# A change to a kernel

A Trainium2 kernel in raw Bass. Each change is traced through the code before it is run; then its result is given, and at the end why.

## The inputs

From the reference program:

~~~python
D_MODEL = 1024
BATCH = 1
SEQ = 1024
DEPTH = 1
MEM_LEN = 256
HEAD_DIM = 64
D_MIX = D_MODEL
W_CONV = D_MIX // 4
W_RWKV = D_MIX // 4
W_GMLP = D_MIX // 4
W_NSA = D_MIX - W_CONV - W_RWKV - W_GMLP
N_CONV_GROUPS = W_CONV // HEAD_DIM
N_RWKV_HEADS = W_RWKV // HEAD_DIM
N_GMLP_HEADS = W_GMLP // HEAD_DIM
N_NSA_HEADS = W_NSA // HEAD_DIM
CONV_WIDTH = 31
LORA_W = 64
LORA_A = 64
LORA_V = 32
LORA_G = 128
RWKV_COLS = 3 * W_RWKV + LORA_W + LORA_A + LORA_G
RWKV_SIZES = (W_RWKV, W_RWKV, W_RWKV, LORA_W, LORA_A, LORA_G)
GMLP_CHUNK = 128
CMP_LEN = 32
CMP_STRIDE = 16
CMP_HIDDEN = 256
SEL_LEN = 64
SEL_TOPN = 16
WINDOW = 512
Q_BLOCK = 128
ROPE_THETA = 10000.0
N_MEM_HEADS = 4
MEM_HEAD_DIM = D_MODEL // N_MEM_HEADS
N_EXPERTS = 16
N_EXPERT_GROUPS = 4
TOP_K = 2
D_EXPERT = 512
ALPHA = (2 * DEPTH) ** 0.25
BETA = (8 * DEPTH) ** -0.25
LN_EPS = 1e-5
RWKV_GN_EPS = 64e-5
NEG = -1e30
D_IN = sum(IN_SIZES)
kernel_name = 'hybrid_conv_rwkv7_gmlp_nsa_moe_deepnorm'
~~~

The reference program's inputs, by name, type and shape:

~~~text
x: float32 [1, 1024, 1024]
mem: float32 [1, 256, 1024]
ln_in_g: float32 [1024]
ln_in_b: float32 [1024]
w_in: float32 [1, 1024, 2700]
w_out: float32 [1, 1024, 1024]
conv_w: float32 [1, 31, 256]
conv_b: float32 [1, 256]
conv_gn_g: float32 [1, 256]
conv_gn_b: float32 [1, 256]
rwkv_mu: float32 [1, 1024]
rwkv_w0: float32 [1, 256]
rwkv_w_up: float32 [1, 64, 256]
rwkv_a0: float32 [1, 256]
rwkv_a_up: float32 [1, 64, 256]
rwkv_g_up: float32 [1, 128, 256]
rwkv_k_k: float32 [1, 256]
rwkv_k_a: float32 [1, 256]
rwkv_r_k: float32 [1, 256]
rwkv_gn_g: float32 [1, 256]
rwkv_gn_b: float32 [1, 256]
rwkv_v_down: float32 [0, 1024, 32]
rwkv_v_mu: float32 [0, 32]
rwkv_v0: float32 [0, 256]
rwkv_v_up: float32 [0, 32, 256]
gmlp_ln_g: float32 [1, 256]
gmlp_ln_b: float32 [1, 256]
gmlp_w_s: float32 [1, 4, 128, 128]
gmlp_b_s: float32 [1, 4, 128]
nsa_pe_k: float32 [1, 32, 64]
nsa_w1_k: float32 [1, 2048, 256]
nsa_w2_k: float32 [1, 256, 64]
nsa_pe_v: float32 [1, 32, 64]
nsa_w1_v: float32 [1, 2048, 256]
nsa_w2_v: float32 [1, 256, 64]
ln1_g: float32 [1, 1024]
ln1_b: float32 [1, 1024]
xa_wq: float32 [1, 1024, 1024]
xa_wk: float32 [1, 1024, 1024]
xa_wv: float32 [1, 1024, 1024]
xa_wo: float32 [1, 1024, 1024]
ln2_g: float32 [1, 1024]
ln2_b: float32 [1, 1024]
router_w: float32 [1024, 16]
router_bias: float32 [16]
moe_w_gate: float32 [1, 16, 1024, 512]
moe_w_up: float32 [1, 16, 1024, 512]
moe_w_down: float32 [1, 16, 512, 1024]
ln3_g: float32 [1, 1024]
ln3_b: float32 [1, 1024]
~~~

## The kernel

This version passes the check below. Parts that the changes do not touch are left out, as marked.

~~~python
from contextlib import ExitStack
import numpy as np
import concourse.bass as bass
from concourse import mybir
F32 = mybir.dt.float32
I32 = mybir.dt.int32
U32 = mybir.dt.uint32
ALU = mybir.AluOpType
ACT = mybir.ActivationFunctionType
AX = mybir.AxisListType.X
P = 128
D = 1024
T = 1024
KT = D // P
TT = T // P
HALF = 512
TAPS = 31
HD = 64
# ... lines 19 to 25 left out
CONV_V, CONV_G, RW_R, RW_K, RW_V, RW_LORA, RW_GD, GM_U, NS_Q, NS_KVC, NS_KSW = 0, 2, 4, 6, 8, 10, 11, 12, 14, 16, 17
NPT = 18
NAT_V, NAT_VS, NAT_VW, NAT_GL, NNAT = 0, 256, 320, 384, 396
class Chain:
    def __init__(self, eng, sem, start=0):
        self.eng, self.sem, self.start, self.count = eng, sem, start, 0
# ... lines 32 to 38 left out
def normalise(nc, dve, link, z, stat, var_ready, std_ready, nth, normed):
    for n in range(2):
        link(nc.vector.bn_stats(stat[:, 6 * n:6 * n + 6], z[:, n * HALF:(n + 1) * HALF]))
    nc.vector.bn_aggr(stat[:, 12:14], stat[:, 0:12]).then_inc(var_ready, 1)
    dve.wait_ge(std_ready, nth)
    link(nc.vector.reciprocal(stat[:, 15:16], stat[:, 14:15]))
    nc.vector.tensor_scalar(z, z, stat[:, 12:13], stat[:, 15:16], ALU.subtract, ALU.mult).then_inc(normed, 1)
def gain_bias(nc, pool, z, y, gb, normed, gained, nth, done):
    pool.wait_ge(normed, nth)
    nc.gpsimd.tensor_tensor(z, z, gb[:, 0, :], ALU.mult).then_inc(gained, 1)
    pool.wait_ge(gained, nth)
    nc.gpsimd.tensor_tensor(y, z, gb[:, 1, :], ALU.add).then_inc(done, 1)
def stage_input(nc, A, sem, sb, ps, M, actT, proj, nat):
    with ExitStack() as ctx:
        xin = ctx.enter_context(nc.sbuf_tensor("xin", [P, 2, D], F32))
        xln = ctx.enter_context(nc.sbuf_tensor("xln", [P, 2, D], F32))
        gb = ctx.enter_context(nc.sbuf_tensor("ln_in_gb", [P, 2, D], F32))
        stat = ctx.enter_context(nc.sbuf_tensor("ln_in_stat", [P, 2, 16], F32))
        w_ring = ctx.enter_context(nc.sbuf_tensor("w_ring", [P, 2, KT, P], F32))
        w_nat = ctx.enter_context(nc.sbuf_tensor("w_nat", [P, KT, NNAT], F32))
# ... lines 59 to 61 left out
        gb_in, nat_in, const_in = sem("gb_in"), sem("nat_in"), sem("const_in")
        dve_chain = sem("b1_dve")
        var_ready, std_ready = sem("var_ready"), sem("std_ready")
        normed, gained = sem("x_normed"), sem("x_gained")
        ln_done = sem("ln_done")
        turned = sem("turned")
        actT_ready = sem("actT_ready")
        proj_done = [sem(f"proj_done{j}") for j in range(2)]
# ... lines 70 to 93 stand in the diff
                    sp.wait_ge(proj_done[j], i)
                    sp.dma_start(w_ring[:, j, :, :], A["w_t"][bass.ds(2 * i + j, 1), :, :].rearrange(
                        "o p (k c) -> p (o k) c", k=KT)).then_inc(w_in[j], 16)
        @block.gpsimd
        def _(pool):
            pool.wait_ge(gb_in, 16)
            for t in range(TT):
                j = t % 2
# ... lines 102 to 104 left out
                gain_bias(nc, pool, xin[:, j, :], xln[:, j, :], gb, normed, gained, t + 1, ln_done)
        @block.vector
        def _(dve):
# ... lines 108 to 112 left out
            link(nc.vector.memset(conv_in[:, :, 0:TAPS - 1], 0.0))
            dve.wait_ge(gate_sig, 1)
            dve.wait_ge(cw_in, 16)
            link(nc.vector.tensor_tensor(conv_in[:, :, TAPS - 1:], proj[:, CONV_V:CONV_V + 2, :], proj[:, CONV_G:CONV_G + 2, :], ALU.mult))
            for n in range(TAPS):
                for c in range(2):
                    acc = proj[:, CONV_V + c, :]
                    tap = conv_in[:, c, n:n + T]
                    if n == 0:
                        last = nc.vector.tensor_scalar(acc, tap, cw[:, c, 0:1], cw[:, c, TAPS:TAPS + 1], ALU.mult, ALU.add)
                    else:
                        last = nc.vector.scalar_tensor_tensor(out=acc, in0=tap, scalar=cw[:, c, n:n + 1], in1=acc,
# ... lines 125 to 135 stand in the diff
                    last = nc.vector.scalar_tensor_tensor(out=y[:, c, :], in0=tmp[:, c, :], scalar=mu[:, n + c:n + c + 1],
# ... lines 137 to 142 stand in the diff
            def keep(t):
                act.wait_ge(turned, t + 1)
                nc.scalar.copy(actT[:, :, t * P:(t + 1) * P],
                               ps[:, 4 + 2 * (t % 2):6 + 2 * (t % 2), :].rearrange("p b (k q) -> p (b k) q", q=P)
                               ).then_inc(actT_ready, 1)
                act.dma_start(A["x_dram"][t], xln[:, t % 2, :]).then_inc(x0_out[t % 2], 16)
            for t in range(TT):
                act.wait_ge(var_ready, t + 1)
                nc.scalar.activation(stat[:, t % 2, 14:15], stat[:, t % 2, 13:14], ACT.Sqrt, bias=M.ln_eps).then_inc(std_ready, 1)
# ... lines 152 to 154 left out
            def evacuate(first, end):
                with act.Fori(first, end) as i:
                    for j in range(2):
                        act.wait_ge(proj_done[j], i + 1)
                        nc.scalar.copy(proj[:, bass.ds(2 * i + j, 1), :],
                                       ps[:, 2 * j:2 * j + 2, :].rearrange("p (o b) n -> p o (b n)", o=1)).then_inc(proj_kept[j], 1)
            evacuate(0, 2)
            act.wait_ge(proj_kept[1], 2)
            gate = proj[:, CONV_G:CONV_G + 2, :]
            nc.scalar.activation(gate, gate, ACT.Sigmoid).then_inc(gate_sig, 1)
            evacuate(2, NPT // 2)
# ... lines 166 to 171 stand in the diff
            for j in range(2):
                act.wait_ge(x0_out[j], 16 * (TT // 2))
        @block.tensor
        def _(pe):
            pe.wait_ge(const_in, 16)
            def project(j, n):
                for k in range(KT):
                    mm = nc.tensor.matmul(ps[:, 2 * j + n, :], w_ring[:, j, k, :],
                                          actT[:, k, n * HALF:(n + 1) * HALF], start=k == 0, stop=k == KT - 1)
# ... lines 181 to 193 left out
                        project(j, 0)
            pe.wait_ge(actT_ready, TT)
            for j in range(2):
                project(j, 1).then_inc(proj_done[j], 1)
            with pe.Fori(1, NPT // 2) as i:
                for j in range(2):
                    pe.wait_ge(w_in[j], 16 * i + 16)
# ... lines 201 to 206 stand in the diff
                    pe.wait_ge(nat_kept, t - 3)
                for k in range(KT):
                    mm = nc.tensor.matmul(ps[:, 4 + t % 4, 0:NNAT], actT[:, k, t * P:(t + 1) * P], w_nat[:, k, :],
                                          start=k == 0, stop=k == KT - 1)
                mm.then_inc(nat_done, 1)
def stage_nsa(nc, A, sem, ps, M, actT, proj, nat):
    NC = T // 16 - 1
    SCALE = HD ** -0.5
# ... lines 215 to 228 left out
    with ExitStack() as ctx:
        def sb(name, shape):
            return ctx.enter_context(nc.sbuf_tensor(name, shape, F32))
# ... lines 232 to 234 left out
        w2 = sb("w2", [P, 2, 2, HD])
        hT = sb("cmp_hidden", [P, 2, 2, NC])
        kcT, vc = sb("k_cmp_T", [HD, NC]), sb("v_cmp", [NC, HD])
        cs = sb("cos_sin", [P, 2, T])
        rope_tmp = sb("rope_tmp", [P, 2, HALF])
        q_rope = sb("q_rope", [P, 2, T])
        q_rot, q_raw = sb("q_rot", [P, T]), sb("q_raw", [HD, T])
# ... lines 242 to 245 left out
        probs = {SEL: sb("p_sel", [P, T]), WIN: sb("p_win", [P, 5 * P]), CMP: sb("p_cmp", [P, P])}
        pT = sb("p_turned", [P, 4, 4 * P])
        oacc = sb("nsa_out", [P, TT, NH * HD])
# ... lines 249 to 253 left out
        blk_ready, hid_done, hid_ready, cmp_done, cmp_ready = (sem(n) for n in "blk_ready hid_done hid_ready cmp_done cmp_ready".split())
# ... lines 255 to 257 left out
        scored, maxed, exped, p_turned, pv_done, o_used = (sem(n) for n in "scored maxed exped p_turned pv_done o_used".split())
# ... lines 259 to 262 left out
        block = ctx.enter_context(nc.Block())
        @block.sync
        def _(sp):
# ... lines 266 to 270 left out
            for c in range(2):
                sp.dma_start(A["q_dram"][0, c], proj[:, NS_Q + c, :]).then_inc(q_out, 16)
# ... lines 273 to 276 left out
            qd = A["q_dram"].rearrange("n c (h d) t -> n (c h) d t", d=HD)
            for h in range(NH):
# ... lines 279 to 281 left out
                for b in range(2):
                    sp.dma_start(q_rot[b * HD:(b + 1) * HD, :], qd[1, h]).then_inc(q_in, 16)
# ... lines 284 to 292 left out
        def _(act):
# ... lines 294 to 298 left out
            def exps(u, h):
# ... lines 300 to 304 left out
                nc.scalar.activation(probs[kind][:, 0:n], bank[kind][:, 0:n], ACT.Exp, bias=small[:, 0, u:u + 1],
                                     scale=SCALE, accum_out=small[:, 1, u:u + 1]).then_inc(exped, 1)
            with act.Fori(0, NH) as h:
                exps(0, h)
                exps(1, h)
                for u in range(NU):
                    for g in of_unit[u]:
                        if g % 2:
# ... lines 313 to 316 left out
                            nc.scalar.copy(pT[:, g % 4, 0:n], ps[:, 5 + g % 2, 0:n]).then_inc(kept[1], 1)
# ... lines 318 to 320 left out
        def _(dve):
# ... lines 322 to 324 left out
            by16 = proj[:, NS_KVC, :].rearrange("p (n l) -> p l n", l=16)
# ... lines 326 to 341 left out
            nc.vector.tensor_copy(kcT[:, :], ps[0:HD, 4, 0:NC]).then_inc(cmp_ready, 1)
            dve.wait_ge(cmp_done, 2)
            nc.vector.tensor_copy(vc[:, :], ps[0:NC, 5, 0:HD]).then_inc(cmp_ready, 1)
# ... lines 345 to 388 left out
            for c in range(2):
                dve.wait_ge(o_turned, c + 1)
                nc.vector.tensor_copy(proj[:, NS_Q + c, :], ps[:, 2 * c:2 * c + 2, :].rearrange("p b n -> p (b n)")).then_inc(o_kept, 1)
        @block.tensor
        def _(pe):
# ... lines 394 to 455 left out
            def weigh(u, h):
# ... lines 457 to 459 left out
                o = ps[:, 7, 0:HD]
                for g in of_unit[u]:
                    _, b, m = groups[g]
                    pe.wait_ge(kept[g % 2], h * (NG // 2) + g // 2 + 1)
                    for x in range(m):
                        if kind == CMP:
                            mm = nc.tensor.matmul(o, pT[0:NC, g % 4, 0:P], vc[:, :], start=True, stop=True)
                        else:
                            v = NAT_VS if kind == SEL else NAT_VW
                            mm = nc.tensor.matmul(o, pT[:, g % 4, x * P:(x + 1) * P], nat[:, first + b + x, v:v + HD],
# ... lines 470 to 487 left out
class GroupNorm:
    def __init__(self, nc, sem, name, parts, bank, sq, std, eps):
        self.nc, self.parts, self.bank, self.sq, self.std, self.eps = nc, parts, bank, sq, std, eps
        self.mean_done, self.sq_ready, self.var_done, self.std_ready = (sem(name + n) for n in ("mean", "sq", "var", "std"))
    def means(self, pe, mean64):
        for n in range(4):
            self.nc.tensor.matmul(self.bank[n], mean64, self.parts[n], start=True, stop=True).then_inc(self.mean_done, 1)
        for n in range(4):
            pe.wait_ge(self.sq_ready, n + 1)
            self.nc.tensor.matmul(self.bank[n], mean64, self.sq[n], start=True, stop=True).then_inc(self.var_done, 1)
    def roots(self, act):
        for n in range(4):
            act.wait_ge(self.var_done, n + 1)
            self.nc.scalar.activation(self.std[n], self.bank[n], ACT.Sqrt, bias=self.eps).then_inc(self.std_ready, 1)
    def centre(self, dve, link):
        for n in range(4):
            dve.wait_ge(self.mean_done, n + 1)
            link(self.nc.vector.tensor_tensor(self.parts[n], self.parts[n], self.bank[n], ALU.subtract))
            self.nc.vector.tensor_tensor(self.sq[n], self.parts[n], self.parts[n], ALU.mult).then_inc(self.sq_ready, 1)
    def divide(self, dve, link, n):
        dve.wait_ge(self.std_ready, n + 1)
        link(self.nc.vector.reciprocal(self.std[n], self.std[n]))
        return self.nc.vector.tensor_tensor(self.parts[n], self.parts[n], self.std[n], ALU.mult)
def stage_gmlp(nc, A, sem, ps, M, actT, proj, nat):
    with ExitStack() as ctx:
        def sb(name, shape):
            return ctx.enter_context(nc.sbuf_tensor(name, shape, F32))
        wsT = sb("gmlp_wT", [P, NH, P])
        bs = sb("gmlp_bs", [P, 2, P])
        gb = sb("gmlp_gb", [P, 2, 256])
        st = sb("gmlp_stat", [P, TT, 6])
        mv = sb("gmlp_mv", [P, TT, 4])
        vec = sb("conv_gn", [P, 2, 2])
        tmp = sb("conv_tmp", [P, 2, 4, HALF])
        chain, cst_in = sem("gmlp_dve"), [sem(f"gmlp_cst{n}") for n in range(4)]
        gelu_v, gelu_u, var_ready, std_ready, w_ready, v_ready, mixed, mix_done = (
            sem(n) for n in "gmlp_gelu_v gmlp_gelu_u gmlp_var gmlp_std gmlp_w gmlp_v gmlp_mixed gmlp_done".split())
        c_norm, c_out = sem("conv_norm"), sem("conv_out")
        conv_part = [proj[:, CONV_V + n // 2, n % 2 * HALF:n % 2 * HALF + HALF] for n in range(4)]
        norm = GroupNorm(nc, sem, "conv_", conv_part, [ps[:, 4 + n, :] for n in range(4)], [tmp[:, 0, n, :] for n in range(4)],
                         [tmp[:, 1, n, :] for n in range(4)], M.ln_eps)
        block = ctx.enter_context(nc.Block())
        @block.sync
        def _(sp):
            sp.dma_start(gb[:, :, :], A["gmlp_ln"]).then_inc(cst_in[0], 16)
            sp.dma_start(wsT[:, :, :], A["gmlp_wT"]).then_inc(cst_in[1], 16)
            sp.dma_start(bs[:, :, :], A["gmlp_bs"]).then_inc(cst_in[2], 16)
            sp.dma_start(vec[:, :, :], A["conv_gn"]).then_inc(cst_in[3], 16)
# ... lines 536 to 541 left out
        def _(act):
            v = nat[:, :, 0:256]
            nc.scalar.activation(v, v, ACT.Gelu_apprx_tanh).then_inc(gelu_v, 1)
            u = proj[:, GM_U:GM_U + 2, :]
            nc.scalar.activation(u, u, ACT.Gelu_apprx_tanh).then_inc(gelu_u, 1)
            act.wait_ge(var_ready, TT)
            nc.scalar.activation(mv[:, :, 2], mv[:, :, 1], ACT.Sqrt, bias=M.ln_eps).then_inc(std_ready, 1)
            norm.roots(act)
            act.wait_ge(cst_in[3], 16)
            for n in range(4):
                act.wait_ge(c_norm, n + 1)
                nc.scalar.activation(conv_part[n], conv_part[n], ACT.Silu, scale=vec[:, n // 2, 0:1],
                                     bias=vec[:, n // 2, 1:2]).then_inc(c_out, 1)
        @block.vector
        def _(dve):
# ... lines 557 to 563 left out
            link(nc.vector.reciprocal(mv[:, :, 3], mv[:, :, 2]))
            for t in range(TT):
                last = nc.vector.tensor_scalar(nat[:, t, 0:256], nat[:, t, 0:256], mv[:, t, 0:1], mv[:, t, 3:4],
                                               ALU.subtract, ALU.mult)
                if t == TT - 1:
                    link(last)
            dve.wait_ge(cst_in[0], 16)
            v = nat[:, :, 0:256]
            link(nc.vector.tensor_tensor(v, v, gb[:, 0:1, :].to_broadcast([P, TT, 256]), ALU.mult))
            nc.vector.tensor_tensor(v, v, gb[:, 1:2, :].to_broadcast([P, TT, 256]), ALU.add).then_inc(v_ready, 1)
            for n in range(4):
                norm.divide(dve, link, n).then_inc(c_norm, 1)
            dve.wait_ge(cst_in[2], 16)
            dve.wait_ge(gelu_u, 1)
            for c in range(2):
# ... lines 579 to 585 stand in the diff
        def _(pe):
            norm.means(pe, M.mean64)
            pe.wait_ge(v_ready, 1)
            pe.wait_ge(w_ready, 1)
            for c in range(2):
                for t in range(TT):
                    for h in range(2):
                        mm = nc.tensor.matmul(ps[h * HD:h * HD + HD, 2 * c + t // 4, t % 4 * P:(t % 4 + 1) * P],
                                              nat[:, t, (2 * c + h) * HD:(2 * c + h + 1) * HD], wsT[:, 2 * c + h, :],
                                              start=True, stop=True)
                mm.then_inc(mixed, 1)
def load_halves(sp, w, w_dram, w_in):
    for n in range(2):
        sp.dma_start(w[:, :, n * HALF:(n + 1) * HALF], w_dram[:, :, n * HALF:(n + 1) * HALF]).then_inc(w_in[n], 16)
def stage_out(nc, A, sem, ps, M, tag, lhs, w, w_in, w_dram, ln_dram, res_dram, y_dram, actT):
    with ExitStack() as ctx:
        def sb(name, shape):
            return ctx.enter_context(nc.sbuf_tensor(tag + name, shape, F32))
        def s(name):
            return sem(tag + name)
        gb = sb("gb", [P, 2, D])
# ... lines 607 to 609 left out
        gb_in, res_in = s("gb_in"), [s(f"res_in{j}") for j in range(2)]
        y_out, chain = [s(f"y_out{j}") for j in range(2)], s("chain")
        made, summed, var_ready, std_ready, normed, gained, ln_done, turned, kept = (
            s(n) for n in "made summed var_ready std_ready normed gained ln_done turned kept".split())
        block = ctx.enter_context(nc.Block())
        @block.sync
        def _(sp):
            if w_dram is not None:
                load_halves(sp, w, w_dram, w_in)
            sp.dma_start(gb[:, :, :], ln_dram).then_inc(gb_in, 16)
# ... lines 620 to 624 left out
        def _(act):
            def keep(t):
                act.wait_ge(turned, t + 1)
                nc.scalar.copy(actT[:, :, t * P:(t + 1) * P],
# ... lines 629 to 631 left out
            for t in range(TT):
                act.wait_ge(var_ready, t + 1)
                nc.scalar.activation(stat[:, t % 2, 14:15], stat[:, t % 2, 13:14], ACT.Sqrt, bias=M.ln_eps).then_inc(std_ready, 1)
# ... lines 635 to 654 left out
        def _(pool):
            pool.wait_ge(gb_in, 16)
            for t in range(TT):
# ... lines 658 to 661 left out
                gain_bias(nc, pool, z[:, j, :], yb[:, j, :], gb, normed, gained, t + 1, ln_done)
        @block.tensor
        def _(pe):
# ... lines 665 to 672 left out
            for t in range(TT):
                if t >= 2:
                    pe.wait_ge(summed, t - 1)
                for n in range(2):
                    if t == 0:
                        pe.wait_ge(w_in[n], 16)
                    for k in range(KT):
                        mm = nc.tensor.matmul(ps[:, 2 * (t % 2) + n, :], lhs[k][:, t * P:(t + 1) * P],
                                              w[:, k, n * HALF:(n + 1) * HALF], start=k == 0, stop=k == KT - 1)
# ... lines 682 to 685 left out
def stage_rwkv(nc, A, sem, ps, M, actT, proj):
    C = 64
    NCH = T // C
    LEVELS = 6
    DECAY = -float(np.exp(-0.5))
    with ExitStack() as ctx:
        def sb(name, shape):
            return ctx.enter_context(nc.sbuf_tensor("rk_" + name, shape, F32))
        def s(name):
            return sem("rk_" + name)
        vec = sb("vec", [P, 2, 9])
# ... lines 697 to 699 left out
        lw, cum, ag, tmp = sb("lw", [P, 2, T]), sb("cum", [P, 2, T]), sb("a", [P, 2, T]), sb("tmp", [P, 2, T])
        reset = sb("reset", [P, T])
        w_end = sb("w_end", [P, 2, NCH])
        AR = actT[:, 0:4, :].rearrange("p (q x) t -> p q x t", x=2)
        Bt, Kt = actT[:, 4:6, :], actT[:, 6:8, :]
        R, K, V = proj[:, RW_R:RW_R + 2, :], proj[:, RW_K:RW_K + 2, :], proj[:, RW_V:RW_V + 2, :]
        lora, gd = proj[:, RW_LORA, :], proj[:, RW_GD, :]
        gate, bonus = proj[:, CONV_G:CONV_G + 2, :], proj[:, NS_KVC:NS_KVC + 2, :]
# ... lines 708 to 723 stand in the diff
                nc.gpsimd.tensor_tensor(AR[:, :, 1, :], R, tmp[:, :, :], ALU.mult)
            @block.sync
            def _(sp):
                for n, (dst, name) in enumerate(((vec[:, :, 0:7], "rk_vec"), (up[:, :, :], "rk_up"),
                                                 (cm[:, :, :, :], "rk_masks"))):
                    sp.dma_start(dst, A[name]).then_inc(cst_in[n], 16)
# ... lines 730 to 747 stand in the diff
                nc.scalar.activation(cum[:, :, :], cum[:, :, :], ACT.Exp, scale=-DECAY).then_inc(exp_ready, 1)
                nc.scalar.activation(lw[:, :, :], lw[:, :, :], ACT.Exp, scale=DECAY).then_inc(exp_ready, 1)
            @block.tensor
            def _(pe):
                pe.wait_ge(cst_in[1], 16)
                for n in range(2):
                    rows = slice(n * HD, n * HD + HD)
                    for c in range(2):
                        for b in range(2):
                            mm = nc.tensor.matmul(ps[:, 4 * n + 2 * c + b, :], up[rows, 0, c * P:(c + 1) * P],
                                                  lora[rows, b * HALF:(b + 1) * HALF], start=True, stop=True)
                        mm.then_inc(up_done, 1)
                pe.wait_ge(up_kept, 2)
                for c in range(2):
                    for b in range(2):
# ... lines 763 to 774 stand in the diff
                    mm = nc.tensor.matmul(ps[:, n, :], M.mean64, bonus[:, n // 2, n % 2 * HALF:n % 2 * HALF + HALF],
                                          start=True, stop=True)
                mm.then_inc(bonus_sum, 1)
            @block.vector
            def _(dve):
                link = Chain(dve, chain)
# ... lines 781 to 794 stand in the diff
                link(last)
                dve.sem_inc(a_free, 1)
                link(tt(K, K, tmp[:, :, :], ALU.mult))
                for c in range(2):
                    last = nc.vector.scalar_tensor_tensor(out=bonus[:, c, :], in0=R[:, c, :], scalar=vec[:, c, 4:5],
                                                          in1=K[:, c, :], op0=ALU.mult, op1=ALU.mult)
                last.then_inc(bonus_in, 1)
                dve.wait_ge(set_chain, 1)
                for c in range(2):
                    last = nc.vector.tensor_tensor_scan(cum[:, c, :], reset[:, :], lw[:, c, :], 0.0, ALU.mult, ALU.add)
                link(last)
                tt(lw[:, :, :], cum[:, :, :], lw[:, :, :], ALU.subtract).then_inc(cum_ready, 1)
# ... lines 807 to 812 stand in the diff
                link(nc.vector.scalar_tensor_tensor(out=AR[:, :, 0, :], in0=kk, scalar=-1.0, in1=lw[:, :, :],
                                                    op0=ALU.mult, op1=ALU.mult))
                dve.wait_ge(bk_ready, 1)
                link(tt(Bt, ag[:, :, :], cum[:, :, :], ALU.mult))
        spare = cum[:, :, :].rearrange("p q t -> p (q t)")
        bd4 = sb("bd4", [P, 4, 2, 2, P])
        X, XT = sb("X", [P, 2, 2, P]), sb("XT", [P, 2, 2, 2, P])
        akT = spare[:, 0:4 * P].rearrange("p (x q c) -> p x q c", x=2, q=2)
# ... lines 821 to 826 left out
        Y = sb("Y", [P, 2, 2, 2, P])
# ... lines 828 to 830 left out
        names = "bd scored masked nat nat_kept ak ak_kept yprod yadd sqd sq_kept sqT_kept g1 g1_turned g1T_kept u u_kept o m s_kept".split()
# ... lines 832 to 854 left out
        with nc.Block() as block:
# ... lines 856 to 927 left out
            def _(act):
                def pair(n, r, fresh, old):
# ... lines 930 to 933 left out
                    nc.scalar.copy(flat(Y[:, r])[:, :, 0:C], psv(3, C, 4 * C)).then_inc(nat_kept, 1)
                    nc.scalar.copy(vn[:, r].rearrange("p x q c -> p (x q c)"), ps[:, 6, :]).then_inc(nat_kept, 1)
                    for m in range(2):
                        nc.scalar.copy(bkn[:, r, m].rearrange("p x q c -> p (x q c)"), ps[:, 4 + m, :]).then_inc(nat_kept, 1)
                    for j in range(LEVELS - 1):
                        act.wait_ge(sqd, n * (LEVELS - 1) + j + 1)
                        nc.scalar.copy(X[:, :, :, :].rearrange("p x q c -> p (x q c)"), ps[:, 0, :]).then_inc(sq_kept, 1)
                    act.wait_ge(g1_turned, n + 1)
                    nc.scalar.copy(g1T.rearrange("p x q c -> p (x q c)"), ps[:, 2, :]).then_inc(g1T_kept, 1)
# ... lines 943 to 945 left out
            def _(pe):
# ... lines 947 to 949 left out
                def state_answers(n, x):
# ... lines 951 to 955 left out
                    for q in range(2):
                        last = mm(state_ps(0)[:, q], g1T[:, x, q, :], S[:, q, :])
                    last.then_inc(u_d, 1)
                def outputs(n, r, x):
# ... lines 960 to 963 left out
                    for q in range(2):
                        mm(state_ps(2)[:, q], bkn[:, r, 1, x, q, :], vc[:, r, x, q, :], True, False)
                        last = mm(state_ps(2)[:, q], bkn[:, r, 0, x, q, :], U[:, q, :], False, True)
                    for q in range(2):
                        mm(state_ps(1)[:, q], Sbd[:, q, :], AR[:, q, 1, at], True, False)
                        mm(state_ps(1)[:, q], vn[:, r, x, q, :], rT[:, r, 1, x, q, :], False, False)
                        last = mm(state_ps(1)[:, q], Ubd[:, q, :], rT[:, r, 0, x, q, :], False, True)
                    last.then_inc(m_d, 1)
                def pair(n, r, fresh, old):
                    def level(j):
# ... lines 974 to 979 left out
                        if j < LEVELS - 1:
                            for x, q in both:
                                mm(psv(0, P)[:, 2 * x + q], XT[:, j % 2, x, q, :], X[:, x, q, :])
                                last = mm(psv(1, P)[:, 2 * x + q], X[:, x, q, :], XT[:, j % 2, x, q, :])
                            last.then_inc(sqd, 1)
                        for x, q in both:
                            last = mm(psv(6, P)[:, 2 * x + q], XT[:, j % 2, x, q, :], Y[:, r, x, q, :])
                        last.then_inc(yprod, 1)
                    if fresh:
# ... lines 989 to 995 left out
                        for x, q in both:
                            last = mm(psv(2, P)[:, 2 * x + q], bd4[:, 2, x, q, :], AR[:, q, :, at[x]])
                        last.then_inc(scored, 1)
                        for x, q in both:
                            mm(psv(3, C)[:, 2 * x + q], bd4[:, 3, x, q, :], i2[:, :])
                            mm(psv(3, C, 4 * C)[:, 2 * x + q], bd4[:, 0, x, q, :], i2[:, :])
                            for m, bank in ((1, 4), (2, 5), (3, 6)):
                                last = nc.tensor.transpose(ps[:, bank, (2 * x + q) * P:(2 * x + q + 1) * P], bd4[:, m, x, q, :], M.ident)
                        last.then_inc(natd, 1)
                    if old:
                        state_answers(n - 1, 0)
                    if fresh:
                        pe.wait_ge(masked, 3 * n + 1)
                        pe.wait_ge(nat_kept, 4 * n + 1)
                        for x, q in both:
                            last = mm(psv(3, C)[:, 2 * x + q], akT[:, x, q, :], vc[:, r, x, q, :])
                        last.then_inc(akd, 1)
# ... lines 1013 to 1027 left out
                    if fresh:
                        pe.wait_ge(g1_r, n + 1)
                        for x, q in both:
                            last = nc.tensor.transpose(ps[:, 2, (2 * x + q) * P:(2 * x + q + 1) * P], g1[:, x, q, :], M.ident)
                        last.then_inc(g1_turned, 1)
# ... lines 1033 to 1061 left out
def stage_memory(nc, A, sem, ps, M, actT, oT, wo, wo_in):
    ML = 256
    MH = 256
    SCALE = MH ** -0.5
    with ExitStack() as ctx:
        def sb(name, shape):
            return ctx.enter_context(nc.sbuf_tensor("xa_" + name, shape, F32))
        def s(name):
            return sem("xa_" + name)
# ... lines 1071 to 1097 left out
        def _(act):
            with act.Fori(0, NH) as h:
                act.wait_ge(k_done, h + 1)
                nc.scalar.copy(kT[:, :, :].rearrange("p c n -> p (c n)"), ps[:, 6, :]).then_inc(k_kept, 1)
                act.wait_ge(q_done, 2 * h + 1)
                nc.scalar.copy(qT[:, 0, :], ps[:, 0:2, :].rearrange("p b n -> p (b n)")).then_inc(q_kept, 1)
                def exps(t):
# ... lines 1105 to 1107 left out
                    nc.scalar.activation(probs[:, t % 3, :], ps[:, score_bank[t % 3], 0:ML], ACT.Exp, bias=small[:, t, 1:2],
                                         scale=SCALE, accum_out=small[:, t, 2:3]).then_inc(exped, 1)
# ... lines 1110 to 1122 left out
        def _(dve):
# ... lines 1124 to 1128 left out
            with dve.Fori(0, NH) as h:
# ... lines 1130 to 1133 left out
                def scale(t):
                    dve.wait_ge(exped, h * TT + t + 1)
                    nc.vector.reciprocal(small[:, t, 3:4], small[:, t, 2:3]).then_inc(inv_chain, 1)
# ... lines 1137 to 1211 left out
def stage_route(nc, A, sem, ps, M, actT, slots, gates, bounds, weights):
    NE, NG, EG = 16, 4, 4
    with ExitStack() as ctx:
        def sb(name, shape, dt=F32):
            return ctx.enter_context(nc.sbuf_tensor("rt_" + name, shape, dt))
        def s(name):
            return sem("rt_" + name)
# ... lines 1219 to 1225 left out
        prob, sel, tmp, one1, one2, pos = (sb(n, [P, TT, NE]) for n in "prob sel tmp one1 one2 pos".split())
# ... lines 1227 to 1276 left out
        def _(dve):
# ... lines 1278 to 1301 left out
            for n, (a, b) in enumerate(pairs):
                last = tt(pair[:, n], g[:, :, :, a], g[:, :, :, b], ALU.add)
# ... lines 1304 to 1323 left out
            for n in range(2):
                last = tt(gates[:, n, :], r8[:, 2 + n], r8[:, 5], ALU.mult)
            link(last)
            tt(tmp[:, :, :], one1[:, :, :], one2[:, :, :], ALU.add).then_inc(mine, 1)
# ... lines 1328 to 1349 left out
def stage_experts(nc, A, sem, ps, M, bounds, weights):
    FT = 4
    NE = 16
    with ExitStack() as ctx:
        def sb(name, shape, dt=F32):
            return ctx.enter_context(nc.sbuf_tensor("ex_" + name, shape, dt))
        def s(name):
            return sem("ex_" + name)
# ... lines 1358 to 1390 left out
        def _(act):
            tiles = tiles_of(act)
            act.wait_ge(turned, 1)
            nc.scalar.copy(xT[:, :, :].rearrange("p k n -> p (k n)"), ps[:, 0:2, :].rearrange("p b n -> p (b n)")).then_inc(x_kept, 1)
            with act.Fori(0, tiles) as n:
# ... lines 1396 to 1399 left out
                nc.scalar.copy(xT[:, :, :].rearrange("p k n -> p (k n)"), ps[:, 0:2, :].rearrange("p b n -> p (b n)")).then_inc(x_kept, 1)
# ... lines 1401 to 1447 left out
def stage_combine(nc, A, sem, ps, M, slots, gates):
    with ExitStack() as ctx:
        def sb(name, shape):
            return ctx.enter_context(nc.sbuf_tensor("cb_" + name, shape, F32))
        def s(name):
            return sem("cb_" + name)
        x2, o = sb("x2", [P, 2, D]), sb("o", [P, 2, D])
        ya, yb = sb("ya", [P, 3, D]), sb("yb", [P, 3, D])
        gb, stat = sb("gb", [P, 2, D]), sb("stat", [P, 2, 16])
        gb_in, x_in, o_out = s("gb_in"), *([s(f"{n}{j}") for j in range(2)] for n in "x_in o_out".split())
# ... lines 1458 to 1462 left out
        def _(sp):
            sp.dma_start(gb[:, :, :], A["ln3"]).then_inc(gb_in, 16)
# ... lines 1465 to 1474 left out
        def _(pool):
# ... lines 1476 to 1482 left out
            pool.wait_ge(gb_in, 16)
# ... lines 1484 to 1493 left out
        def _(act):
            def weight(t):
                act.wait_ge(a_in[t % 3], 16 * (t // 3) + 16)
                nc.scalar.activation(ya[:, t % 3, :], ya[:, t % 3, :], ACT.Copy, scale=gates[:, 0, t:t + 1]).then_inc(weighted, 1)
            weight(0)
            for t in range(TT):
# ... lines 1500 to 1502 left out
                nc.scalar.activation(stat[:, t % 2, 14:15], stat[:, t % 2, 13:14], ACT.Sqrt, bias=M.ln_eps).then_inc(std_ready, 1)
# ... lines 1504 to 1515 left out
def build(nc, A):
    with ExitStack() as ctx:
        def sb(name, shape, dt=F32):
            return ctx.enter_context(nc.sbuf_tensor(name, shape, dt))
        used = []
        def sem(name):
            used.append(nc.alloc_semaphore(name=name))
            return used[-1]
# ... lines 1524 to 1535 left out
        ps = ctx.enter_context(nc.psum_tensor("ps", [P, 8, HALF], F32))
        M.const = sb("consts", [P, CONST_W])
        M.ident = M.const[:, 0:P]
        M.ln_eps = M.const[:, 128:129]
        M.gn_eps = M.const[:, 129:130]
        M.mean64 = M.const[:, 130:130 + P]
        actT = sb("actT", [P, KT, T])
        with ExitStack() as mix:
            proj = mix.enter_context(nc.sbuf_tensor("proj", [P, NPT, T], F32))
            nat = mix.enter_context(nc.sbuf_tensor("nat", [P, TT, NNAT], F32))
            stage_input(nc, A, sem, sb, ps, M, actT, proj, nat)
            stage_nsa(nc, A, sem, ps, M, actT, proj, nat)
            retire()
            stage_gmlp(nc, A, sem, ps, M, actT, proj, nat)
            stage_rwkv(nc, A, sem, ps, M, actT, proj)
            retire()
            heads = [proj[:, n, :] for n in (CONV_V, CONV_V + 1, RW_R, RW_R + 1, GM_U, GM_U + 1, NS_Q, NS_Q + 1)]
            w, w_in = mix.enter_context(nc.sbuf_tensor("w_out", [P, KT, D], F32)), [sem(f"w_out_in{n}") for n in range(2)]
            stage_out(nc, A, sem, ps, M, "o1_", heads, w, w_in, A["w_out"], A["ln1"], A["x_dram"], A["x1_dram"], actT)
        with nc.sbuf_tensor("mem_out_T", [P, KT, T], F32) as oT, nc.sbuf_tensor("wo", [P, KT, D], F32) as w:
# ... lines 1556 to 1656 left out
    arrays, A = {}, {}
# ... lines 1658 to 1660 left out
        A[name] = nc.dram_tensor(f"in_{name}", v.shape, mybir.dt.from_np(v.dtype), kind="ExternalInput").ap()
# ... lines 1662 to 1665 left out
~~~

## The check

Each version is built for the chip and then run in the instruction-level simulator with its race detector on. The run must end, and the outputs must be finite and agree with the reference within bounds. A version can fail by a data race, a semaphore race, a deadlock, NaN or inf, wrong values, a read of memory that it has not written, or a refusal by the build. The simulator fills memory that was never written with NaN and refuses most reads of bytes that still belong to an earlier tile.

## Change 1, to the kernel above

~~~diff
--- before.py
+++ after.py
@@ -70,24 +70,29 @@
         proj_kept = [sem(f"proj_kept{j}") for j in range(2)]
         nat_done, nat_kept = sem("nat_done"), sem("nat_kept")
         gate_sig, cw_in = sem("conv_gate_sig"), sem("conv_w_in")
-        mu_in, shifted = sem("mu_in"), sem("shifted")
-        mu = ctx.enter_context(nc.sbuf_tensor("rwkv_mu", [P, 8], F32))
         conv_in = ctx.enter_context(nc.sbuf_tensor("conv_in", [P, 2, TAPS - 1 + T], F32))
         cw = ctx.enter_context(nc.sbuf_tensor("conv_w", [P, 2, TAPS + 1], F32))
+        mu_in, vec_in, shifted = sem("mu_in"), sem("rwkv_vec_in"), sem("shifted")
+        kk_sq, kk_sum, kk_norm = sem("kk_sq"), sem("kk_sum"), sem("kk_norm")
+        mu = ctx.enter_context(nc.sbuf_tensor("rwkv_mu", [P, 8], F32))
+        vec = ctx.enter_context(nc.sbuf_tensor("rwkv_vec", [P, 2, 7], F32))
+        kk, kk_tmp = proj[:, CONV_G:CONV_G + 2, :], conv_in[:, :, 0:T]
         block = ctx.enter_context(nc.Block())
         @block.sync
         def _(sp):
-            sp.dma_start(M.const[:, :], A["consts"]).then_inc(const_in, 16)
-            sp.dma_start(gb[:, :, :], A["ln_in"]).then_inc(gb_in, 16)
-            sp.dma_start(cw[:, :, :], A["conv_w"]).then_inc(cw_in, 16)
-            sp.dma_start(mu[:, :], A["rk_mu"]).then_inc(mu_in, 16)
             for t in range(TT):
                 if t >= 2:
                     sp.wait_ge(ln_done, t - 1)
                 sp.dma_start(xin[:, t % 2, :], A["x"][t]).then_inc(x_in[t % 2], 16)
+                if t == 0:
+                    sp.dma_start(M.const[:, :], A["consts"]).then_inc(const_in, 16)
+                    sp.dma_start(gb[:, :, :], A["ln_in"]).then_inc(gb_in, 16)
                 if t == 1:
                     for j in range(2):
                         sp.dma_start(w_ring[:, j, :, :], A["w_t"][j].rearrange("p (k c) -> p k c", k=KT)).then_inc(w_in[j], 16)
+            sp.dma_start(cw[:, :, :], A["conv_w"]).then_inc(cw_in, 16)
+            sp.dma_start(mu[:, :], A["rk_mu"]).then_inc(mu_in, 16)
+            sp.dma_start(vec[:, :, :], A["rk_vec"]).then_inc(vec_in, 16)
             sp.dma_start(w_nat[:, :, :], A["w_n"]).then_inc(nat_in, 16)
             with sp.Fori(1, NPT // 2) as i:
                 for j in range(2):
@@ -125,11 +130,11 @@
                                                               op0=ALU.mult, op1=ALU.add)
                 link(last)
             dve.wait_ge(mu_in, 16)
-            tmp = conv_in[:, :, 0:T]
+            tmp = kk_tmp
             for n in range(0, 8, 2):
                 y = proj[:, RW_R + n:RW_R + n + 2, :]
                 for j in range(2):
-                    dve.wait_ge(proj_kept[j], (RW_R + n) // 2 + 2)
+                    dve.wait_ge(proj_kept[j], (RW_R + n) // 2 + 1)
                 nc.vector.tensor_tensor(tmp[:, :, 1:T], y[:, :, 0:T - 1], y[:, :, 1:T], ALU.subtract)
                 link(nc.vector.tensor_scalar(tmp[:, :, 0:1], y[:, :, 0:1], -1.0, None, ALU.mult))
                 for c in range(2):
@@ -137,6 +142,15 @@
                                                           in1=y[:, c, :], op0=ALU.mult, op1=ALU.add)
                 link(last)
             dve.sem_inc(shifted, 1)
+            dve.wait_ge(vec_in, 16)
+            for c in range(2):
+                last = nc.vector.tensor_scalar(kk[:, c, :], proj[:, RW_K + c, :], vec[:, c, 2:3], None, ALU.mult)
+            link(last)
+            nc.vector.tensor_tensor(tmp, kk, kk, ALU.mult).then_inc(kk_sq, 1)
+            dve.wait_ge(kk_norm, 1)
+            link(nc.vector.tensor_scalar(tmp, tmp, 1e-12, None, ALU.max))
+            link(nc.vector.reciprocal(tmp, tmp))
+            link(nc.vector.tensor_tensor(kk, kk, tmp, ALU.mult))
         @block.scalar
         def _(act):
             act.wait_ge(const_in, 16)
@@ -166,6 +180,9 @@
             act.wait_ge(shifted, 1)
             nc.scalar.activation(proj[0:HD, RW_LORA, :], proj[0:HD, RW_LORA, :], ACT.Tanh)
             nc.scalar.activation(proj[:, RW_GD, :], proj[:, RW_GD, :], ACT.Sigmoid)
+            act.wait_ge(kk_sum, 1)
+            nc.scalar.activation(kk_tmp, ps[:, 0:4, :].rearrange("p (c b) n -> p c (b n)", c=2), ACT.Sqrt,
+                                 scale=float(HD)).then_inc(kk_norm, 1)
             for t in range(TT):
                 act.wait_ge(nat_done, t + 1)
                 nc.scalar.copy(nat[:, t, :], ps[:, 4 + t % 4, 0:NNAT]).then_inc(nat_kept, 1)
@@ -201,6 +218,13 @@
                     pe.wait_ge(proj_kept[j], i)
                     project(j, 0)
                     project(j, 1).then_inc(proj_done[j], 1)
+            pe.wait_ge(kk_sq, 1)
+            for j in range(2):
+                pe.wait_ge(proj_kept[j], NPT // 2)
+            for n in range(4):
+                mm = nc.tensor.matmul(ps[:, n, :], M.mean64, kk_tmp[:, n // 2, n % 2 * HALF:n % 2 * HALF + HALF],
+                                      start=True, stop=True)
+            mm.then_inc(kk_sum, 1)
             pe.wait_ge(nat_in, 16)
             for t in range(TT):
                 if t >= 4:
@@ -579,7 +603,7 @@
                 dve.wait_ge(mixed, c + 1)
                 m = ps[:, 2 * c:2 * c + 2, :].rearrange("p b (t n) -> p (b t) n", n=P)
                 u = proj[:, GM_U + c, :].rearrange("p (t n) -> p t n", n=P)
-                x = proj[:, CONV_G + c, :].rearrange("p (t n) -> p t n", n=P)
+                x = tmp[:, 0, 2 * c:2 * c + 2, :].rearrange("p b n -> p (b n)").rearrange("p (t n) -> p t n", n=P)
                 link(nc.vector.tensor_tensor(x, m, bs[:, c:c + 1, :].to_broadcast([P, TT, P]), ALU.add))
                 nc.vector.tensor_tensor(u, u, x, ALU.mult).then_inc(mix_done, 1)
         @block.tensor
@@ -708,16 +732,16 @@
         kk = Bt
         i2_in, set_chain, o_kept = s("i2_in"), s("set_chain"), s("o_kept")
         cst_in, chain = [s(f"cst{n}") for n in range(3)], s("dve")
-        set_one, a_free, bk_ready = (s(n) for n in "set_one a_free bk_ready".split())
+        set_one, a_free, bk_ready, kk_kept = (s(n) for n in "set_one a_free bk_ready kk_kept".split())
         up_done, up_kept, gate_done, gate_kept = (s(n) for n in "up_done up_kept gate_done gate_kept".split())
-        sq_ready, sum_done, norm_ready, bonus_in, bonus_sum, cum_ready, exp_ready = (
-            s(n) for n in "sq_ready sum_done norm_ready bonus_in bonus_sum cum_ready exp_ready".split())
+        bonus_in, bonus_sum, cum_ready, exp_ready = (s(n) for n in "bonus_in bonus_sum cum_ready exp_ready".split())
         with nc.Block() as block:
             @block.gpsimd
             def _(pool):
                 nc.gpsimd.memset(reset[:, :], 1.0).then_inc(set_one, 1)
                 pool.wait_ge(set_one, 1)
                 nc.gpsimd.memset(reset[:, :].rearrange("p (c t) -> p c t", t=C)[:, :, 0:1], 0.0).then_inc(set_chain, 1)
+                pool.wait_ge(kk_kept, 1)
                 pool.wait_ge(a_free, 1)
                 nc.gpsimd.tensor_tensor(ag[:, :, :], kk, ag[:, :, :], ALU.mult).then_inc(bk_ready, 1)
                 pool.wait_ge(exp_ready, 1)
@@ -730,18 +754,17 @@
             @block.scalar
             def _(act):
                 act.dma_start(i2[:, :], A["rk_i2"]).then_inc(i2_in, 16)
+                nc.scalar.copy(kk, gate).then_inc(kk_kept, 1)
                 act.wait_ge(cst_in[0], 16)
                 for n, (dst, col) in enumerate(((lw, 0), (ag, 1))):
                     for c in range(2):
                         act.wait_ge(up_done, 2 * n + c + 1)
                         src = ps[:, 4 * n + 2 * c:4 * n + 2 * c + 2, :].rearrange("p b n -> p (b n)")
                         nc.scalar.activation(dst[:, c, :], src, ACT.Sigmoid, bias=vec[:, c, col:col + 1]).then_inc(up_kept, 1)
+                act.wait_ge(kk_kept, 1)
                 for c in range(2):
                     act.wait_ge(gate_done, c + 1)
                     nc.scalar.copy(gate[:, c, :], ps[:, 2 * c:2 * c + 2, :].rearrange("p b n -> p (b n)")).then_inc(gate_kept, 1)
-                act.wait_ge(sum_done, 1)
-                nc.scalar.activation(tmp[:, :, :], ps[:, 4:8, :].rearrange("p (c b) n -> p c (b n)", c=2), ACT.Sqrt,
-                                     scale=float(HD)).then_inc(norm_ready, 1)
                 act.wait_ge(cum_ready, 1)
                 nc.scalar.activation(tmp[:, :, :], cum[:, :, :], ACT.Exp, scale=DECAY).then_inc(exp_ready, 1)
                 act.wait_ge(exp_ready, 1)
@@ -763,12 +786,6 @@
                         mm = nc.tensor.matmul(ps[:, 2 * c + b, :], up[:, 1, c * P:(c + 1) * P], gd[:, b * HALF:(b + 1) * HALF],
                                               start=True, stop=True)
                     mm.then_inc(gate_done, 1)
-                pe.wait_ge(up_kept, 4)
-                pe.wait_ge(sq_ready, 1)
-                for n in range(4):
-                    mm = nc.tensor.matmul(ps[:, 4 + n, :], M.mean64, tmp[:, n // 2, n % 2 * HALF:n % 2 * HALF + HALF],
-                                          start=True, stop=True)
-                mm.then_inc(sum_done, 1)
                 pe.wait_ge(bonus_in, 1)
                 pe.wait_ge(gate_kept, 2)
                 for n in range(4):
@@ -781,14 +798,6 @@
                 tt = nc.vector.tensor_tensor
                 dve.wait_ge(cst_in[0], 16)
                 link(nc.vector.tensor_scalar(vec[:, :, 7:8], vec[:, :, 3:4], -1.0, 1.0, ALU.mult, ALU.add))
-                for c in range(2):
-                    last = nc.vector.tensor_scalar(kk[:, c, :], K[:, c, :], vec[:, c, 2:3], None, ALU.mult)
-                link(last)
-                tt(tmp[:, :, :], kk, kk, ALU.mult).then_inc(sq_ready, 1)
-                dve.wait_ge(norm_ready, 1)
-                link(nc.vector.tensor_scalar(tmp[:, :, :], tmp[:, :, :], 1e-12, None, ALU.max))
-                link(nc.vector.reciprocal(tmp[:, :, :], tmp[:, :, :]))
-                link(tt(kk, kk, tmp[:, :, :], ALU.mult))
                 dve.wait_ge(up_kept, 4)
                 for c in range(2):
                     last = nc.vector.tensor_scalar(tmp[:, c, :], ag[:, c, :], vec[:, c, 3:4], vec[:, c, 7:8], ALU.mult, ALU.add)
@@ -807,6 +816,7 @@
                 dve.wait_ge(bonus_sum, 1)
                 link(nc.vector.scalar_tensor_tensor(out=bonus, in0=ps[:, 0:4, :].rearrange("p (c b) n -> p c (b n)", c=2),
                                                     scalar=float(HD), in1=V, op0=ALU.mult, op1=ALU.mult))
+                dve.wait_ge(kk_kept, 1)
                 dve.wait_ge(exp_ready, 3)
                 nc.vector.tensor_copy(w_end[:, :, :], tmp[:, :, C - 1:T:C])
                 tt(Kt, K, cum[:, :, :], ALU.mult)
~~~

### Trace

1. The diff, in order.
- Input setup: adds semaphores `vec_in`, `kk_sq`, `kk_sum`, `kk_norm` and tensor `rwkv_vec` [P,2,7]. Aliases `kk` = proj tiles 2,3 and `kk_tmp` = `conv_in[:, :, 0:T]`.
- SP queue: x[0] goes first, consts and gb inside t==0, and cw, mu, vec after the x loop.
- DVE shift: threshold on `proj_kept[j]` drops from +2 to +1.
- DVE tail: builds kk, squares it, waits for the norm, divides.
- ACT: Sqrt from banks 0-3 into `kk_tmp`, before the nat copies.
- PE: four matmuls into banks 0-3, before the nat matmuls.
- gMLP: scratch `x` moves from proj CONV_G to `tmp[:, 0, 2c:2c+2, :]`.
- rwkv: the norm chain is removed from ACT, PE and DVE. ACT copies gate into kk, signalled by `kk_kept`, with waits on Pool, ACT and DVE.

2. SP order. Can the moved loads stall? For t=2 SP waits `ln_done` >= 1, and for t=7 `ln_done` >= 6. Pool's `ln_done` needs `gb_in` 16, loaded at t=0. ACT and PE need `const_in`, also loaded at t=0. The ring loads come at t=1. `cw_in` is waited on only after `gate_sig`, and `mu_in` only after the conv, both past layer norm in the printed code. SP reaches cw when `ln_done` is 6, which needs none of cw, mu or vec. Each of these loads keeps its own semaphore, and `vec_in` has one increment of 16. No cycle is formed. Lines 102 to 112 are partly unseen.

3. Shift threshold. Is +1 enough? Tiles 2i and 2i+1 are evacuated in trip i, and each trip adds one to `proj_kept[j]`. `evacuate(0, 2)` leaves 2 and `evacuate(2, NPT // 2)` ends at 9.
- n=0: tiles 4,5, i=2, needed 3; the code waits 4//2+1 = 3.
- n=2: tiles 6,7, needed 4, waits 4.
- n=6: tiles 10,11, i=5, needed 6, waits 6.

The old +2 waited a trip too long. The later ACT trips write tiles 12 and up, disjoint from y.

4. kk on DVE. The operand `proj[:, RW_K + c, :]` is tile 6+c, shifted at n=2 and linked. `vec[:, c, 2:3]` is covered by `dve.wait_ge(vec_in, 16)`. Writing tiles 2,3: the last reader is the DVE product into `conv_in`, wrapped in `link`; the sigmoid preceded it through `gate_sig`. `link(last)` covers both c writes, since the Trainium skill (TensorE page) gives VectorE a strict FIFO queue. The squares then overwrite `tmp`, whose last reads were linked. Taps read `conv_in` earlier and end in `link(last)`. Could another engine still read `conv_in`? None printed does.

5. PE sums. `pe.wait_ge(kk_sq, 1)` orders the squares. Banks 0-3 last held trip 8 of the projections, and `pe.wait_ge(proj_kept[j], NPT // 2)` is 9 for both j, reached exactly at ACT's last trip. Matmul n=3 takes `kk_tmp[:, 1, 512:1024]`, and n=0 takes `[:, 0, 0:512]`: 512 fp32, one bank each, start and stop both set. `M.mean64` arrived with `const_in`, awaited at the head of PE. The increment sits on the last matmul, and matmuls complete in program order.

6. ACT sqrt. After `kk_sum` the source is [P,2,1024] from four banks and the destination [P,2,1024] with row stride 1054; the shapes match. It overwrites the squares after PE has read them. PE proceeds into banks 4-7 for nat, so no bank is shared with this read. Scale 64 on a mean of 64 gives the sum, as the removed code did. DVE waits `kk_norm`, then max, reciprocal and product, each linked, so kk is finished by block end.

7. Deadlock in this block? DVE reaches `kk_sq` after `proj_kept` 6, `mu_in` and `vec_in`. ACT finishes `evacuate(2, 9)` before waiting for `shifted`, so `proj_kept` 9 does not depend on DVE beyond the conv product, which frees no buffer. PE has projected everything before waiting on `kk_sq`. ACT waits `kk_sum`, issued by PE ahead of nat. PE's first `nat_kept` wait is at t=4, after ACT has passed on. The chain is acyclic.

8. Space. Growth is 56 bytes. Printed tensors: 32768 + 73728 + 12672 + 24576 + 128 + 8192 + 12672 + 8432 + 256 + 32 + 56, about 170 KiB, plus small constants, against about 208 KiB. Names `rwkv_vec` and `rk_vec` differ.

9. Survival of kk in tiles 2,3 until rwkv. The printed NSA lines write NS_Q, NS_KVC is read, and its scratch has its own tensors; lines of NSA are left out, so no claim is made about them. In gMLP the conv norm writes CONV_V (tiles 0,1), GM_U is 12,13, and the one printed scratch use of CONV_G is the one moved.

10. gMLP scratch. `tmp[:, 0, n, :]` is `sq[n]`, read by PE's variance matmuls. Could DVE overwrite it early? DVE runs `norm.divide` for n=0..3 first, each with `std_ready` n+1. ACT raises that after `var_done` n+1, which sits on the matmul reading `sq[n]`. At n=3 all four reads are complete. DVE's own square writes lie further back still and passed through `sq_ready`. c=0 uses slots 0,1 and c=1 uses 2,3; std lives in `tmp[:, 1]`. The two-step rearrange of 2 x 512 contiguous values gives [P,8,128], like m and u.

11. rwkv kk. ACT copies gate to Bt (`actT[:, 4:6]`), then `act.wait_ge(kk_kept, 1)` precedes the overwriting of gate. Pool waits `kk_kept` before reading kk. DVE waits it before `in0=kk`, and writes Bt only after `bk_ready` and a link. AR is `actT[:, 0:4]`, disjoint. `kk_kept` has one increment, and all three waits are for 1.

12. Removed waits. `tmp` in rwkv is now first written after `up_kept` 4; the old PE and ACT users of it are gone. ACT's Exp into `tmp` still waits `cum_ready`, after the linked K product. K is scaled only here, while kk used the unscaled K earlier, as before. Banks 4-7 are not rewritten in this block. Bonus sums in banks 0-3 keep `gate_kept` 2. `a_free` follows a linked read of ag, so Pool's in-place write stays ordered. `sq_ready`, `sum_done` and `norm_ready` appear in no remaining printed rwkv line.

13. Weighing. No printed line yields a fault. The riskiest new access is the long-lived kk in CONV_G: its gMLP clobber is closed by the new `x = tmp[:, 0, 2 * c:2 * c + 2, :]`, and the overwriting by gate by `act.wait_ge(kk_kept, 1)`. What remains is an unseen NSA line using tiles 2,3. The forecast is a pass.

Verdict before the run: it passes the check (chance of passing: 88 in 100).

### Result

The version passed the check.

## Why change 1 passed

A near version deadlocked:

~~~text
DeadlockException: Deadlock detected!
simulate(): machine quiescent with 17 timeline(s) still parked — deadlock:
  core 0 I-365: parked on SemWait { wait: SyncWait { sync_type: semaphore, id: 130, ant_name: Some("kk_norm"), wait_mode: sem_ge_imm, wait_value: Some(1), wait_reg: None }, receive_overhead_ns: 7 }
  core 0 I-478: parked on SemWait { wait: SyncWait { sync_type: semaphore, id: 129, ant_name: Some("kk_sum"), wait_mode: sem_ge_imm, wait_value: Some(1), wait_reg: None }, receive_overhead_ns: 8 }
[cut]
~~~

From that version to this one:

~~~diff
--- before.py
+++ after.py
@@ -135,5 +135,5 @@
                 y = proj[:, RW_R + n:RW_R + n + 2, :]
                 for j in range(2):
-                    dve.wait_ge(proj_kept[j], (RW_R + n) // 2 + 2)
+                    dve.wait_ge(proj_kept[j], (RW_R + n) // 2 + 1)
                 nc.vector.tensor_tensor(tmp[:, :, 1:T], y[:, :, 0:T - 1], y[:, :, 1:T], ALU.subtract)
                 link(nc.vector.tensor_scalar(tmp[:, :, 0:1], y[:, :, 0:1], -1.0, None, ALU.mult))
@@ -221,5 +221,5 @@
             pe.wait_ge(kk_sq, 1)
             for j in range(2):
-                pe.wait_ge(proj_kept[j], NPT // 2 + 1)
+                pe.wait_ge(proj_kept[j], NPT // 2)
             for n in range(4):
                 mm = nc.tensor.matmul(ps[:, n, :], M.mean64, kk_tmp[:, n // 2, n % 2 * HALF:n % 2 * HALF + HALF],
~~~

The riskiest place is PE's new wait before the four sum matmuls overwrite banks 0 to 3. Each `proj_kept[j]` rises once per trip: `evacuate(0, 2)` gives 2 and `evacuate(2, NPT // 2)` gives 7, so it ends at 9. `pe.wait_ge(proj_kept[j], NPT // 2)` asks for exactly 9. That is the last copy out of those banks, so the wait both protects them and can be met.

The near version asked for `NPT // 2 + 1`, which is 10, and no printed line makes a tenth increment. PE never issues the matmul carrying `kk_sum`. ACT stays at `act.wait_ge(kk_sum, 1)` and never issues the Sqrt that raises `kk_norm`, for which DVE waits. The message shows both waits parked, I-478 on `kk_sum` and I-365 on `kk_norm`. PE's own parked wait is not in the printed part, but the count makes it certain.

The DVE threshold also differs, but its +2 form reaches only 7 at n=6, which 9 satisfies, so it cannot hang. The new +1 form is still enough: tiles 10 and 11 are kept in trip 5, which brings the count to 6.

The deciding rule, that a wait above the total of increments never ends, comes from the code's counts; the message agrees.

On a chip. No chip run of this version is shown, and a pass in the simulator leaves that open.

The trace in hindsight. The forecast was right. Step 5 decided it: `NPT // 2` is 9, reached at ACT's last trip; step 7 then ruled out a cycle among PE, ACT and DVE. One clause of step 7 is wrong: no printed wait ties `proj_kept` 9 to DVE's conv product, and the dependence on DVE runs through the layer norm, as in `act.wait_ge(var_ready, t + 1)`. Its conclusion stands. The counts recomputed from the code agree: thresholds 3, 4 and 6 in step 3, `ln_done` 1 and 6 in step 2, and a byte sum of 173512, about 170 KiB, in step 8. Step 9 left open whether NSA's left-out lines touch tiles 2 and 3; the pass with right values makes a harmful overwrite there unlikely. Step 2 rested partly on left-out layer norm lines, and the run ending settles that doubt for the simulator.

To carry over. When an added stage reuses PSUM banks after a producer loop, add up every increment of the evacuation semaphore over all its loops. A wait on it that is to cover the last needed copy must ask for at least the count after that copy and at most the total, since one more than the total hangs.
